# A change to a kernel

A Trainium2 kernel in raw Bass. Each change is traced through the code before it is run; then its result is given, and at the end why.

## The inputs

From the reference program:

~~~python
D_MODEL = 2048
BATCH = 1
SEQ = 256
DEPTH = 1
MOBA_HEADS = 8
MOBA_HEAD_DIM = 128
MOBA_WIDTH = MOBA_HEADS * MOBA_HEAD_DIM
MOBA_BLOCK = 256
MOBA_TOPK = 3
MOBA_Q_CHUNK = 64
PARTIAL_ROPE_DIM = MOBA_HEAD_DIM // 4
MLA_HEADS = 8
MLA_NOPE_DIM = 128
MLA_ROPE_DIM = 64
MLA_V_DIM = 128
MLA_Q_RANK = 512
MLA_KV_RANK = 256
MLA_WIDTH = MLA_HEADS * MLA_V_DIM
MLA_Q_BLOCK = 128
ROPE_THETA = 500000.0
D_FF = -(-8 * D_MODEL // (3 * 256)) * 256
EPS = 1e-6
N_BRANCHES = 2
IN_SIZES = (MOBA_WIDTH, MOBA_WIDTH, MOBA_WIDTH, MLA_Q_RANK, MLA_KV_RANK, MLA_ROPE_DIM, N_BRANCHES * D_MODEL)
IN_COLS = sum(IN_SIZES)
GLA_HEADS = 4
GLA_DK = 128
GLA_DV = 256
GLA_RANK = 16
GLA_TAU = 16.0
GLA_CHUNK = 64
DIFF_HEADS = 4
DIFF_DQK = 128
DIFF_DV = 2 * DIFF_DQK
Q_BLOCK = 128
D_FF_2 = 5632
CONV_W = 3
GLA_QK = GLA_HEADS * GLA_DK
GLA_V = GLA_HEADS * GLA_DV
DIFF_QK = DIFF_HEADS * 2 * DIFF_DQK
DIFF_V = DIFF_HEADS * DIFF_DV
MIX_WIDTH = GLA_V + DIFF_V
IN_COLS_2 = sum(IN_SPLITS)
def setup_inputs(seed=0):
    out = dict(first_inputs(seed))
    for name, value in second_inputs(seed + 1).items():
        if name != "x":
            out[name + "_2"] = value
    return out
def setup_inputs(seed=0):
    import zlib
    import numpy as np
    out = dict(_drawn_inputs(seed))
    spreads = {}
    factors = {'attn_norm': 5.311,
     'q_norm': 8.0,
     'kv_norm': 8.0,
     'b_alpha_2': 2.754,
     'lambda_q1_2': 8.0,
     'conv_b_2': 4.983,
     'ffn_norm': 8.0}
    for name, (base, spread) in spreads.items():
        noise = np.random.default_rng([zlib.crc32(name.encode()), seed]).standard_normal(out[name].shape)
        drawn = base * np.exp(spread * noise) if base else spread * noise
        out[name] = __import__('jax').numpy.asarray(drawn.astype(out[name].dtype))
    for name, factor in factors.items():
        out[name] = (out[name] * factor).astype(out[name].dtype)
    return out
~~~

## The kernel

This version passes the check below. Parts that the changes do not touch are left out, as marked.

~~~python
from contextlib import ExitStack
import numpy as np
import concourse.bass as bass
from concourse import mybir
F32 = mybir.dt.float32
F32R = mybir.dt.float32r
I32 = mybir.dt.int32
ALU = mybir.AluOpType
ACT = mybir.ActivationFunctionType
AX = mybir.AxisListType
ds = bass.ds
P = 128
TT = 2
T = P * TT
W = 512
CK = 2
RING = 4
LEAD = 3
# ... lines 19 to 21 left out
KD = D // P
DT = D // W
DFF = 5632
KF = DFF // P
FT = DFF // W
# ... lines 27 to 31 left out
QKV = 3 * MH * MD
# ... lines 33 to 39 left out
GH, GK, GV, GR = 4, 128, 256, 16
# ... lines 41 to 51 left out
TWO_PI = (6.28125, 0.0019350051879882812, 3.0198494e-07)
MAGIC = 12582912.0
LAMBDA_INIT = 0.2
A0, E0, H0, B0, R0, M0 = 0, 8192, 22528, 26624, 34816, 47104
END = 53200
# ... lines 57 to 62 stand in the diff
    def at(self, k):
        if self.per == 0 or (isinstance(self.i, int) and self.i == 0):
            return self.start + k
        return self.i * self.per + (self.start + k)
    def low(self, k):
        return self.start + k + (self.per * self.i if isinstance(self.i, int) else self.per)
class Chain:
    def __init__(self, eng, sem):
        self.eng, self.sem, self.base, self.k = eng, sem, 0, 0
        self.i, self.i0, self.per = 0, 0, 0
    def loop(self, i, i0, per):
        self.base, self.k = self.base + self.k, 0
        self.i, self.i0, self.per = i, i0, per
    def end(self, turns):
        assert self.k == self.per, f"the body's chain has {self.k} steps, not {self.per}"
        self.base, self.k, self.per = self.base + turns * self.per, 0, 0
    def mark(self, ins):
        ins.then_inc(self.sem, 1)
        self.k += 1
# ... lines 82 to 86 left out
    def step(self, ins):
        self.mark(ins)
        self.join()
def pairs(eng, n):
    yield 0
    if n > 1:
        with eng.Fori(1, n) as i:
            yield i
def due(g, first, period, step, n):
    turn, rest = divmod(g - first - step, period)
# ... lines 97 to 101 left out
def two_blocks(nc, a, out):
    ctx = ExitStack()
    with ctx:
# ... lines 105 to 107 left out
        def sem(name):
            return ctx.enter_context(nc.semaphore(name))
        def at(name, word, shape, dt=F32):
            return nc.alloc_sbuf_tensor_at(name, [P] + shape, dt, offset=base + 4 * word)
# ... lines 112 to 117 stand in the diff
        gates = at("gates", E0, [TT, 2 * D])
        qkv = at("qkv", E0 + 8192, [TT, QKV])
        qm = at("qm", E0 + 8192, [TT, UQ])
        kvm = at("kvm", E0 + 8192 + TT * UQ, [TT, UKV])
# ... lines 122 to 128 left out
        raw = at("raw", R0, [RING, CK, W])
# ... lines 130 to 134 left out
        stg = at("stg", m, [TT, W]); m += 1024
        stg2 = at("stg2", m, [TT, W]); m += 1024
        res = at("res", m, [TT, W])
# ... lines 138 to 187 left out
        ss_h4, ss_h, rs_h = stat(12, 8), stat(20, 2), stat(22, 2)
# ... lines 189 to 199 left out
        acc = [psum(f"acc{j}", [P, TT, W]) for j in range(2)]
        mis = [psum(f"mis{j}", [P, 4, T]) for j in range(2)]
        misf = [x[:, :, :].rearrange("p a b -> p (a b)") for x in mis]
        accf = [x[:, :, :].rearrange("p a b -> p (a b)") for x in acc]
        raw_in = [sem(f"raw_in{j}") for j in range(RING)]
        hi_ready = sem("hi_ready")
        lo_ready = sem("lo_ready")
        chunk_used = sem("chunk_used")
        acc_free = [sem(f"acc_free{j}") for j in range(2)]
        staged = sem("staged")
        turned = sem("turned")
# ... lines 211 to 216 stand in the diff
        o2_half, down2_half = sem("o2_half"), sem("down2_half")
        table_ok = sem("table_ok")
        att_in = sem("att_in")
        att_turned = sem("att_turned")
# ... lines 221 to 229 left out
        rstd_ok = sem("rstd_ok")
# ... lines 231 to 269 left out
        res_in = sem("res_in")
# ... lines 271 to 283 left out
        w_uq, w_ukv = rows_of(a["w_uq"]), rows_of(a["w_ukv"])
        w_a, w_b, w_out = rows_of(a["w_branch_a"]), rows_of(a["w_branch_b"]), rows_of(a["w_out"])
        w_gate, w_up, w_down = rows_of(a["w_gate"]), rows_of(a["w_up"]), rows_of(a["w_down"])
        w_o2, w_f2, w_fo2 = rows_of(a["w_o_2"]), rows_of(a["w_ffn_in_2"]), rows_of(a["w_ffn_out_2"])
        PH = {}
# ... lines 289 to 295 stand in the diff
        n_item = 0
        for name, tiles, k, items in order:
            PH[name] = (n_chunk, n_tile, n_item, k // CK)
            n_chunk += tiles * k // CK
            n_tile += tiles if name != "ga" else 0
            n_item += items
        SQ = dict(x=2, c=3, h=7, f=11, x2=13, m0=17, m1=18, x3=20, g0=24, g1=25)
# ... lines 303 to 308 stand in the diff
            return 2 * (item + 1)
        def needs(c, t):
            if c < RING:
                return HALVES.index((t, c // 2)) + 1
            return HALVES.index((1, c // 2)) + 1
        block = ctx.enter_context(nc.Block())
        @block.sync
        def _(sp):
# ... lines 317 to 320 left out
            def load(n, c, src):
                slot = (n.start + c) % RING
                if n.low(c) >= RING:
                    sp.wait_ge(lo_ready, n.at(c - RING + 1))
                w = src.shape[2]
                sp.dma_start(raw[:, slot, :, 0:w], src).then_inc(raw_in[slot], 16)
            def tile(n, c0, w, col, k, width=W):
                for c in range(k // CK):
                    load(n, c0 + c, w[:, CK * c:CK * c + CK, ds(col, width)])
            def plain(phase, w, col, k, n_pairs):
                n0 = PH[phase][0]
# ... lines 332 to 338 stand in the diff
                            load(n, c, w[:, CK * c:CK * c + CK, ds(col, W)])
                    else:
                        tile(n, 0, w, col + i * (2 * W), k)
                    tile(n, k // CK, w, (col + W) + i * (2 * W), k)
            def couple(phase, w1, w2, col1, col2, k, n_pairs):
                n0 = PH[phase][0]
                per = 2 * k // CK
                for i in pairs(sp, n_pairs):
                    n = Count(n0, i, per)
                    tile(n, 0, w1, col1 + i * W, k)
                    tile(n, k // CK, w2, col2 + i * W, k)
            plain("qkv", w_in, 0, KD, 3)
            plain("gate0", w_in, C_GATE, KD, 2)
            tile(Count(PH["cq"][0]), 0, w_in, C_CQ, KD)
            tile(Count(PH["ckv"][0]), 0, w_in, C_CKV, KD, W_CKV)
            for j in range(3):
                tile(Count(PH["uq"][0]), 2 * j, w_uq, j * W, 4)
            for j in range(4):
                tile(Count(PH["ukv"][0]), j, w_ukv, j * W, 2)
# ... lines 358 to 364 stand in the diff
            sp.wait_ge(lo_ready, PH["ga"][0] - RING + 1)
            sp.dma_start(raw_ga[:, slot, :, 0:GR], w_in2[:, :, C2["ga"]:C2["ga"] + GR]).then_inc(raw_in[slot], 16)
            for j, col in enumerate(BESIDE):
                tile(Count(PH["in2b"][0]), j * PH["in2b"][3], w_in2, col, KD)
            for i in pairs(sp, DT // 2):
                n = Count(PH["o2"][0], i, 2 * KD // CK)
                for j in range(2):
                    col = j * W + i * (2 * W)
# ... lines 373 to 377 left out
            for t in range(TT):
                for j in range(DT):
                    sp.wait_ge(fin_ok, DT * t + j + 1)
                    sp.dma_start(out[0, t * P:(t + 1) * P, j * W:(j + 1) * W],
                                 frow[:, t, j * W:(j + 1) * W]).then_inc(out_done, 16)
            sp.wait_ge(out_done, 16 * DT * TT)
        @block.tensor
        def _(pe):
            def turn(item, src, pair, blocks=4, wait=True):
                if wait:
                    pe.wait_ge(staged, stages(item))
                for kb in range(blocks):
                    for t in range(TT):
                        last = nc.tensor.transpose(mis[pair][:, kb, t * P:(t + 1) * P],
                                                   src[:, t, kb * P:(kb + 1) * P], ident[:, :])
                last.then_inc(turned, 1)
            def tile(n, c0, k, x, tile_no, par, width=W, k0=0, sides=None, hook=None, beside=None):
                for c in range(k // CK):
# ... lines 396 to 399 left out
                    if c == 0 and tile_no.low(0) >= 2:
                        pe.wait_ge(acc_free[par], tile_no.at(0))
                    if sides is not None and c % 2 == 0:
                        pe.wait_ge(side, sides + c // 2 + 1)
                    slot = (n.start + c0 + c) % RING
                    pe.wait_ge(lo_ready, n.at(c0 + c + 1))
                    for kk in range(CK):
                        kb = c * CK + kk
                        for t in range(TT):
# ... lines 409 to 411 left out
                            wh, wl = hi[:, slot, kk, 0:width], lo[:, slot, kk, 0:width]
# ... lines 413 to 415 left out
                    last.then_inc(chunk_used, 1)
            def by_token(n, c0, k, x, tile_no, par, first, halves=None, side_of=None, hook=None, half_done=None):
                last_c = k // CK - 1
                def products(c, t):
                    slot = (n.start + c0 + c) % RING
                    for kk in range(CK):
# ... lines 422 to 425 left out
                        wh, wl = hi[:, slot, kk, :], lo[:, slot, kk, :]
# ... lines 427 to 454 left out
            def tiles_of(tile0, i=0, per=0):
                return Count(tile0 - tile0 % 2, i, per)
            def plain(phase, k, x, n_pairs, sides=None, item=None):
                n0, t0, _, per = PH[phase]
                with pe.Fori(0, n_pairs) as i:
                    n = Count(n0, i, 2 * per)
                    for j in range(2):
                        hook = None
                        if item is not None:
                            hook = {4: lambda j=j: turn(i * 2 + (item + j), stg, 0)}
                        tile(n, j * per, k, x, tiles_of(t0 + j, i, 2), (t0 + j) % 2,
                             sides=sides if j == 0 else None, hook=hook)
            def couple(phase, k, xs, n_pairs, hooks, sides=None, k0=(0, 0)):
                n0, t0, _, per = PH[phase]
                with pe.Fori(0, n_pairs) as i:
                    n = Count(n0, i, 2 * per)
                    for j in range(2):
                        tile(n, j * per, k, xs, tiles_of(t0 + j, i, 2), (t0 + j) % 2, k0=k0[j],
                             sides=sides if j == 0 else None,
                             hook={4: lambda: hooks(i)} if hooks and j == 0 else None)
# ... lines 475 to 566 left out
            n0, t0, _, per = PH["qkv"]
            by_token(Count(n0), 0, KD, xa, tiles_of(t0), t0 % 2, 0, side_of=x_side,
                     hook={(1, 0): lambda: x_item(1), (2, 0): lambda: x_item(2), (3, 0): lambda: x_item(3),
# ... lines 570 to 576 left out
            n0, t0, _, per = PH["gate0"]
# ... lines 578 to 582 left out
            n0, t0, _, per = PH["ckv"]
            tile(Count(n0), 0, KD, xa, tiles_of(t0), t0 % 2, width=W_CKV,
                 hook={4: lambda: turn(i0, stg, 0)})
            n0, t0, _, per = PH["uq"]
            for j in range(3):
                if j == 1:
                    turn(i0 + 1, stg, 0, blocks=2)
                if j == 0:
                    pe.wait_ge(side, i0 + 1)
                tile(Count(n0), 2 * j, 4, ct, tiles_of(t0 + j), (t0 + j) % 2)
            n0, t0, _, per = PH["ukv"]
            pe.wait_ge(side, i0 + 2)
            for j in range(4):
                tile(Count(n0), j, 2, ct, tiles_of(t0 + j), (t0 + j) % 2, k0=4)
            def mla_rope():
                pe.wait_ge(roped, 2)
                for tile_no in (t0 - 2, t0 - 1):
                    pe.wait_ge(acc_free[tile_no % 2], 2 * (tile_no // 2 + 1))
# ... lines 601 to 609 left out
            n0, t0, _, per = PH["gate1"]
# ... lines 611 to 617 left out
            n0, t0, _, per = PH["branch"]
            for i in pairs(pe, DT):
# ... lines 620 to 626 left out
                tile(n, per, 8, xb, tiles_of(t0 + 1, i, 2), (t0 + 1) % 2, k0=8,
                     hook=None if isinstance(i, int) else {0: lambda: turn(i + (i0 - 1), stg, 0)})
            i1 = PH["out"][2]
            n0, t0, _, per = PH["out"]
            tile(Count(n0), 0, KD, xa, tiles_of(t0), t0 % 2, sides=i0,
                 hook={4: lambda: turn(i1 - 1, stg, 0)})
            for j in range(1, DT):
# ... lines 634 to 642 stand in the diff
                 hook={4: lambda: turn(i4 - 1, stg, 0)})
            tile(Count(n0), per, KD, xb, tiles_of(t0 + 1), (t0 + 1) % 2)
            n1 = PH["ga"][0]
            pe.wait_ge(lo_ready, n1 + 1)
            for kb in range(KD):
                o = misf[1][0:GR, 0:T]
                wh, wl = (x[:, n1 % RING, kb, 0:GR] for x in (hi_ga, lo_ga))
# ... lines 650 to 652 left out
            last.then_inc(chunk_used, 1)
# ... lines 654 to 658 left out
            n0, t0, _, per = PH["in2b"]
            def evicted(tile_no):
                pe.wait_ge(acc_free[tile_no % 2], 2 * (tile_no // 2 + 1))
            def gla_steps(g):
                h = due(g, GLA_FIRST, GLA_PERIOD, 0, GH)
                if h is not None:
                    if h == 0:
                        pe.wait_ge(side, i4)
# ... lines 667 to 781 left out
        def _(act):
# ... lines 783 to 785 left out
            def split(n, c, width=W):
                slot = (n.start + c) % RING
                act.wait_ge(raw_in[slot], landed(n, c))
                if n.low(c) >= RING:
                    act.wait_ge(chunk_used, n.at(c - RING + 1))
                nc.scalar.activation(hi[:, slot, :, 0:width], raw[:, slot, :, 0:width], ACT.Copy)\
                    .then_inc(hi_ready, 1)
            def root(k, dst):
                act.wait_ge(var_ok, k + 1)
                nc.scalar.activation(dst, dst, ACT.Sqrt).then_inc(root_ok, 1)
            def side_hi(item, dst, kb, gain=None, pair=0, blocks=4):
                act.wait_ge(turned, item + 1)
                if gain is None:
                    for half in range(2):
                        last = nc.scalar.activation(dst[0][:, ds(kb + 2 * half, 2), :],
                                                    mis[pair][:, 2 * half:2 * half + 2, :], ACT.Copy)
                else:
                    for j in range(blocks):
                        last = nc.scalar.activation(dst[0][:, ds(kb + j, 1), :], mis[pair][:, j:j + 1, :],
                                                    ACT.Copy, scale=gain[j])
                last.then_inc(hi_side, 1)
            def results(n, c):
                act.wait_ge(chunk_used, n.at(c + 1))
# ... lines 809 to 813 left out
            def keep(item, ss4, j):
                act.wait_ge(staged, stages(item) - 1)
                for t in range(TT):
                    last = square(stg[:, t, :], stg2[:, t, :], ss4[:, 4 * t + j:4 * t + j + 1])
                last.then_inc(squares, 1)
                nc.scalar.activation(hres[:, :, j * W:(j + 1) * W], stg[:, :, :], ACT.Copy).then_inc(staged, 1)
# ... lines 820 to 894 left out
            n0, t0, _, per = PH["gate0"]
# ... lines 896 to 917 left out
            for c in range(6):
                if c == LEAD:
# ... lines 920 to 927 left out
                    act.wait_ge(rstd_ok, 2)
# ... lines 929 to 942 left out
            n0, t0, _, per = PH["gate1"]
            n = Count(n0)
            for c in range(4 * per):
# ... lines 946 to 951 left out
                if c == MLA_FIRST:
                    act.wait_ge(krt_turned, 1)
                    nc.scalar.activation(qrt[:, :, :], mis[0][:, :, :], ACT.Copy)
                    nc.scalar.activation(krt[:, :, :], mis[1][:, 0:2, :], ACT.Copy).then_inc(krt_in, 1)
# ... lines 956 to 970 left out
            i1 = PH["out"][2]
            n0, t0, _, per = PH["out"]
            for j in range(DT):
                for c in range(per):
                    if c == LEAD and j > 0:
                        keep(i1 + j - 1, ss_h4, j - 1)
                    if c == 7 and j == 0:
                        side_hi(i1 - 1, xa, 4 * (DT - 1))
                    if c == 7 and j > 0:
# ... lines 980 to 1010 stand in the diff
            n0, t0, _, per = PH["in2a"]
            n = Count(n0)
            for c in range(2 * per):
                if c == LEAD:
                    keep(i3 + DT - 1, ss_f4, DT - 1)
                    root(3, rs_f)
# ... lines 1017 to 1022 left out
                if c == per + 4:
                    root(4, rs_x2)
                    act.wait_ge(rstd_ok, 5)
# ... lines 1026 to 1029 left out
            act.wait_ge(raw_in[n1 % RING], landed(Count(n1), 0))
            act.wait_ge(chunk_used, n1 - RING + 1)
# ... lines 1032 to 1034 left out
            def gla_steps(g):
# ... lines 1036 to 1054 left out
                for half in range(2):
                    h = due(g, GLA_FIRST, GLA_PERIOD, 5 + half, GH)
                    if h is not None:
                        act.wait_ge(gl_dec, 2 * h + half + 1)
                        gx = g_x[:, 4 * half:4 * half + 4, :].rearrange("p a b -> p (a b)")
                        chain.step(nc.scalar.activation(gx, gx, ACT.Abs))
                        nc.scalar.activation(gx, gx, ACT.Exp, scale=-1.0 / 16.0).then_inc(gl_exp, 1)
# ... lines 1062 to 1065 left out
            def silu(par, col):
                for t in range(TT):
                    nc.scalar.activation(sig[:, t, col:col + W], acc[par][:, t, :], ACT.Silu,
                                         scale=rs_in2[:, t:t + 1]).then_inc(acc_free[par], 1)
# ... lines 1070 to 1194 left out
        def _(dve):
            chain = Chain(dve, dve_chain)
            V = nc.vector
            def split(n, c, width=W):
                slot = (n.start + c) % RING
                dve.wait_ge(hi_ready, n.at(c + 1))
                V.tensor_tensor(lo[:, slot, :, 0:width], raw[:, slot, :, 0:width],
                                hi[:, slot, :, 0:width].bitcast(F32), ALU.subtract).then_inc(lo_ready, 1)
# ... lines 1203 to 1209 left out
            def norm4(k, ss4, ss, rs, after):
                dve.wait_ge(squares, after)
                chain.step(V.tensor_reduce(ss, ss4.rearrange("p (t j) -> p t j", t=TT), AX.X, ALU.add))
                norm(k, ss, rs, D, 0)
            def side_lo(item, dst, kb, gain=None, pair=0, blocks=4):
                dve.wait_ge(hi_side, item + 1)
                if gain is None:
                    for half in range(2):
                        last = V.tensor_tensor(dst[1][:, ds(kb + 2 * half, 2), :],
                                               mis[pair][:, 2 * half:2 * half + 2, :],
                                               dst[0][:, ds(kb + 2 * half, 2), :].bitcast(F32), ALU.subtract)
                else:
                    for j in range(blocks):
                        last = V.scalar_tensor_tensor(dst[1][:, ds(kb + j, 1), :], mis[pair][:, j:j + 1, :], gain[j],
                                                      dst[0][:, ds(kb + j, 1), :].bitcast(F32), ALU.mult, ALU.subtract)
                last.then_inc(side, 1)
            def results(n, c):
                dve.wait_ge(chunk_used, n.at(c + 1))
# ... lines 1228 to 1395 left out
            n0, t0, _, per = PH["gate1"]
# ... lines 1397 to 1404 left out
            def gated(par, dst, col):
                for t in range(TT):
                    V.tensor_tensor(dst[:, t, :], acc[par][:, t, :], gates[:, t, ds(col, W)], ALU.mult)\
                        .then_inc(acc_free[par], 1)
            def mix(tile_b, col):
                par = (t0 + 1) % 2
                gated(par, stg2, col)
                dve.wait_ge(acc_free[par], tile_b.at(2))
                V.tensor_tensor(stg[:, :, :], stg[:, :, :], stg2[:, :, :], ALU.add).then_inc(staged, 2)
            even = t0 - t0 % 2
            odd = (t0 + 1) - (t0 + 1) % 2
            for i in pairs(dve, DT):
                n = Count(n0, i, 2 * per)
                first = isinstance(i, int)
                for c in range(2 * per):
# ... lines 1420 to 1426 left out
                    if c == 7:
                        if first:
                            for par in range(2):
                                dve.wait_ge(acc_free[par], 2 * ((t0 + 1 - par) // 2))
# ... lines 1431 to 1433 left out
            def add(item, n, c, par, old):
                results(n, c)
                for t in range(TT):
                    V.tensor_tensor(stg[:, t, :], acc[par][:, t, :], old[:, t, :], ALU.add).then_inc(acc_free[par], 1)
                V.engine_nop().then_inc(staged, 1)
            i1 = PH["out"][2]
            n0, t1, _, per = PH["out"]
            for j in range(DT):
                for c in range(per):
# ... lines 1443 to 1445 left out
                    if c == LEAD and j > 0:
                        dve.wait_ge(res_in, 16 * j)
# ... lines 1448 to 1453 left out
            n0, t0, i2, per = PH["ffn"]
            def swiglu(n, gate_tiles):
                par = (t0 + 1) % 2
                dve.wait_ge(acc_free[t0 % 2], gate_tiles)
                results(n, -1)
                for t in range(TT):
# ... lines 1460 to 1490 stand in the diff
            n0, t0, _, per = PH["in2a"]
            n = Count(n0)
            for c in range(2 * per):
                if c == LEAD:
                    add(i3 + DT - 1, n, -1, (t0 - 1) % 2, hres[:, :, (DT - 1) * W:])
                    norm4(3, ss_f4, ss_f, rs_f, SQ["f"])
                if c == 7:
                    side_lo(i3 + DT - 1, xb, 12, [gfin[:, q:q + 1] for q in range(12, 16)])
                for t in range(TT):
                    if c == per + t:
                        dve.wait_ge(gbc_in, 16)
                        dve.wait_ge(staged, stages(i3 + DT - 1))
                        V.scalar_tensor_tensor(hres[:, t, :], hres[:, t, :], rs_f[:, t:t + 1],
                                               gfbc[:, :], ALU.mult, ALU.mult).then_inc(x2_ok, 1)
                if c == per + 4:
                    dve.wait_ge(squares, SQ["x2"])
                    V.tensor_scalar(rs_x2, ss_x2, 1.0 / D, EPS, ALU.mult, ALU.add).then_inc(var_ok, 1)
                    dve.wait_ge(root_ok, 5)
                    chain.step(V.reciprocal(rs_x2, rs_x2))
                    V.tensor_tensor(rs_in2, rs_x2, rs_f, ALU.mult).then_inc(rstd_ok, 1)
                    dve.wait_ge(rstd_ok, 5)
# ... lines 1512 to 1517 left out
            V.tensor_tensor(lo_ga[:, n1 % RING, :, 0:GR], raw_ga[:, n1 % RING, :, 0:GR],
                            hi_ga[:, n1 % RING, :, 0:GR].bitcast(F32), ALU.subtract).then_inc(lo_ready, 1)
            n0, t0, i4, per = PH["in2b"]
            def gla_steps(g):
                h = due(g, GLA_FIRST, GLA_PERIOD, 14, GH)
                if h is not None:
                    dve.wait_ge(gl_sq, h + 1)
                    V.tensor_copy(proj2[:, :, C2["gv"] + h * GV:C2["gv"] + (h + 1) * GV],
                                  misf[1][:, 0:2 * GV].rearrange("p (t e) -> p t e", t=TT)).then_inc(gl_out, 1)
# ... lines 1527 to 1884 left out
~~~

## The check

Each version is built for the chip and then run in the instruction-level simulator with its race detector on. The run must end, and the outputs must be finite and agree with the reference within bounds. A version can fail by a data race, a semaphore race, a deadlock, NaN or inf, wrong values, a read of memory that it has not written, or a refusal by the build. The simulator fills memory that was never written with NaN and refuses most reads of bytes that still belong to an earlier tile.

## Change 1, to the kernel above

~~~diff
--- before.py
+++ after.py
@@ -57,6 +57,13 @@
 V_ATT, V_Q, V_KV, V_FFN, V_FIN, V_PRE2, V_PRE3, V_BAL, V_GLA, V_DIF, V_ROWS = 0, 16, 20, 22, 38, 54, 70, 86, 90, 92, 94
 V_CW, V_CB = 94, 94 + 3 * KF
 V_ALL = V_CB + KF
+F_KIND = "SPPSPSPP"
+F_S = (0, 3, 5)
+F_SLOT = (0, 1, 3, 5, 2, 4)
+F_FIRST = 1
+F_NEW = FT - F_FIRST
+F_PER = 2 * KD // CK
+FD, FE, FF_, FG = 0, 1, 2, 3
 class Count:
     def __init__(self, start, i=0, per=0):
         self.start, self.i, self.per = start, i, per
@@ -112,6 +119,18 @@
         xa = [at("xa_hi", A0, [KD, T], F32R), at("xa_lo", A0 + 4096, [KD, T], F32R)]
         xb = [at("xb_hi", B0, [KD, T], F32R), at("xb_lo", B0 + 4096, [KD, T], F32R)]
         ff = [at("ff_hi", A0, [KF, T], F32R), at("ff_lo", A0 + KF * T, [KF, T], F32R)]
+        ff_raw = at("ff_raw", A0, [KF, T])
+        ff_lo = at("ff_in_place_lo", A0, [KF, T], F32R)
+        ff_hi = at("ff_top_hi", A0 + KF * T, [KF, T], F32R)
+        f0 = A0 + KF * T
+        xf = at("xf", f0, [3, 2, 4, P], F32R)
+        xf_raw = at("xf_raw", f0, [3, 2, 4, P])
+        tf = at("tf", f0 + 3072, [2, 2, 3, W], F32R)
+        tf_raw = at("tf_raw", f0 + 3072, [2, 2, 3, W])
+        dsum = at("dsum", f0 + 9216, [TT, W])
+        usum = at("usum", f0 + 10240, [TT, W])
+        wf = at("wf", R0, [6, 2, CK, W], F32R)
+        wf_raw = at("wf_raw", R0, [6, 2, CK, W])
         xin = at("xin", H0, [TT, D])
         hres = at("hres", H0, [TT, D])
         ct = [at("ct_hi", H0 + 1024, [6, T], F32R), at("ct_lo", H0 + 1024 + 6 * T, [6, T], F32R)]
@@ -211,6 +230,13 @@
         hi_side = sem("hi_side")
         side = sem("side")
         x_in = [sem(f"x_in{j}") for j in range(8)]
+        f_in = [sem(f"f_in{j}") for j in range(6)]
+        f_hi, f_lo, f_used = sem("f_hi"), sem("f_lo"), sem("f_used")
+        t1_ok, t2_ok, t3_ok, t4_ok = sem("t1_ok"), sem("t2_ok"), sem("t3_ok"), sem("t4_ok")
+        t_hi, t_lo, t_used = sem("t_hi"), sem("t_lo"), sem("t_used")
+        xf_sum, xf_hi, xf_lo = sem("xf_sum"), sem("xf_hi"), sem("xf_lo")
+        p1_out, v_ok, x_ok, u_ok, y_ok = sem("p1_out"), sem("v_ok"), sem("x_ok"), sem("u_ok"), sem("y_ok")
+        tile_sum, gate_ok, ff_out = sem("tile_sum"), sem("gate_ok"), sem("ff_out")
         x_turned, x_hi_ok, x_side = sem("x_turned"), sem("x_hi_ok"), sem("x_side")
         x3_staged, x3_turned = sem("x3_staged"), sem("x3_turned")
         x3_hi_ok, x3_side = sem("x3_hi_ok"), sem("x3_side")
@@ -289,7 +315,7 @@
         order = [
             ("qkv", 6, KD, 0), ("gate0", 4, KD, 0), ("cq", 1, KD, 1), ("ckv", 1, KD, 1),
             ("uq", 3, 4, 0), ("ukv", 4, 2, 0),
-            ("gate1", 4, KD, 0), ("branch", 8, 8, 4), ("out", 4, KD, 4), ("ffn", 2 * FT, KD, FT),
+            ("gate1", 4, KD, 0), ("branch", 8, 8, 4), ("out", 4, KD, 4), ("ffn", 2 * F_FIRST, KD, FT),
             ("down", 4, KF, 4), ("in2a", 2, KD, 0), ("ga", 1, CK, 0), ("in2b", NB, KD, 4),
             ("o2", 4, KD, 0), ("ffn2", 2 * FT, KD, FT), ("down2", 4, KF, 0)]
         n_chunk = n_tile = 0
@@ -303,6 +329,14 @@
         X_AT = {2: (1,), 4: (2, 3), 5: (4, 5), 6: (6, 7)}
         def half_bank(h):
             return misf[h // 2 % 2][:, h % 2 * W:(h % 2 + 1) * W]
+        def f_chunk(i, k, h):
+            return F_PER * (i - F_FIRST) + 2 * k + h
+        def f_slot(c):
+            return F_SLOT[c % 6]
+        def f_set(i, k):
+            return len(F_S) * (i - F_FIRST) + F_S.index(k)
+        F_END = F_PER * F_NEW
+        F_OLD = PH["ffn"][0] + F_PER * F_FIRST
         def gains(row, n=4):
             return [vec[:, row + q:row + q + 1] for q in range(n)]
         def stages(item):
@@ -332,7 +366,10 @@
                 per = 2 * k // CK
                 for i in pairs(sp, n_pairs):
                     n = Count(n0, i, per)
-                    if phase == "qkv" and isinstance(i, int):
+                    if phase == "down" and isinstance(i, int):
+                        for c in range(RING, k // CK):
+                            load(n, c, w[:, CK * c:CK * c + CK, ds(col, W)])
+                    elif phase == "qkv" and isinstance(i, int):
                         for c in range(k // CK):
                             for h in ((0,), (1,), (), (2, 3), (4, 5), (6, 7), (), ())[c]:
                                 x_half(h)
@@ -358,7 +395,27 @@
             plain("gate1", w_in, C_GATE + D, KD, 2)
             couple("branch", w_a, w_b, 0, 0, 8, DT)
             plain("out", w_out, 0, KD, 2)
-            couple("ffn", w_gate, w_up, 0, 0, KD, FT)
+            couple("ffn", w_gate, w_up, 0, 0, KD, F_FIRST)
+            def ffn_chunk(i, k, h):
+                c = f_chunk(i, k, h)
+                if c < 2:
+                    sp.wait_ge(lo_ready, F_OLD)
+                elif c < 4:
+                    sp.wait_ge(chunk_used, F_OLD - 2)
+                elif c < 6:
+                    sp.wait_ge(chunk_used, F_OLD)
+                else:
+                    sp.wait_ge(f_used, c - 6 + 1)
+                src = (w_gate, w_up)[h][:, CK * k:CK * k + CK, i * W:(i + 1) * W]
+                sp.dma_start(wf_raw[:, f_slot(c), 1, :, :], src).then_inc(f_in[f_slot(c)], 16)
+            for i in range(F_FIRST, FT):
+                for k in range(KD // CK):
+                    for h in range(2):
+                        ffn_chunk(i, k, h)
+            for c in range(RING):
+                sp.wait_ge(f_used, F_END - 2 if c < 2 else F_END - 3)
+                sp.dma_start(raw[:, (PH["down"][0] + c) % RING, :, :], w_down[:, CK * c:CK * c + CK, 0:W])\
+                    .then_inc(raw_in[(PH["down"][0] + c) % RING], 16)
             plain("down", w_down, 0, KF, 2)
             plain("in2a", w_in2, 0, KD, 1)
             slot = PH["ga"][0] % RING
@@ -634,9 +691,84 @@
                 tile(Count(n0), j * per, KD, xa, tiles_of(t0 + j), (t0 + j) % 2,
                      hook={4: lambda j=j: turn(i1 + j - 1, stg, 0)})
             i2 = PH["ffn"][2]
-            couple("ffn", KD, xb, FT, lambda i: turn(i + (i2 - 1), stg, 0), sides=i1)
+            n0, t0, _, per = PH["ffn"]
+            tile(Count(n0), 0, KD, xb, tiles_of(t0), t0 % 2, sides=i1, hook={4: lambda: turn(i2 - 1, stg, 0)})
+            tile(Count(n0), per, KD, xb, tiles_of(t0 + 1), (t0 + 1) % 2)
+            par = t0 % 2
+            bank_p1, bank_q7 = misf[0][:, 0:W], misf[0][:, W:2 * W]
+            bank_q5, bank_q6 = misf[1][:, 0:W], misf[1][:, W:2 * W]
+            c11, c21 = acc[par][:, 0, :], acc[par][:, 1, :]
+            c12, c22 = acc[1 - par][:, 0, :], acc[1 - par][:, 1, :]
+            def xp(kb, t):
+                return [xb[j][:, kb, t * P:(t + 1) * P] for j in range(2)]
+            def product(o, x, wh, wl, first, end):
+                nc.tensor.matmul(o, x[0], wh, start=first, stop=False)
+                nc.tensor.matmul(o, x[0], wl, start=False, stop=False)
+                return nc.tensor.matmul(o, x[1], wh, start=False, stop=end)
+            def strassen(i, k):
+                ca, cb, g = f_chunk(i, k, 0), f_chunk(i, k, 1), f_set(i, k)
+                first, end = k == F_S[0], k == F_S[-1]
+                sa, sb, st, q = f_slot(ca), f_slot(cb), g % 2, F_S.index(k)
+                b11, b21 = ([wf[:, sa, p, kk, :] for p in range(2)] for kk in range(2))
+                t3, b22 = ([wf[:, sb, p, kk, :] for p in range(2)] for kk in range(2))
+                t1, t2, t4 = ([tf[:, st, p, j, :] for p in range(2)] for j in range(3))
+                form = [[xf[:, q, p, j, :] for p in range(2)] for j in range(4)]
+                a11, a12, a22 = xp(2 * k, 0), xp(2 * k + 1, 0), xp(2 * k + 1, 1)
+                old = i - F_FIRST
+                pe.wait_ge(f_lo, ca + 1)
+                if first and old:
+                    pe.wait_ge(p1_out, old)
+                product(bank_p1, a11, *b11, first, end)
+                if not first:
+                    product(c11, a12, *b21, False, False).then_inc(f_used, 1)
+                pe.wait_ge(f_lo, cb + 1)
+                if i == F_FIRST:
+                    pe.wait_ge(xf_lo, q + 1)
+                if first and old:
+                    pe.wait_ge(x_ok, old)
+                last = product(bank_q7, form[FD], *t3, first, end)
+                if not first:
+                    last = product(c12, form[FG], *b22, False, False)
+                    last.then_inc(f_used, 1)
+                pe.wait_ge(t_lo, g + 1)
+                if first and old:
+                    pe.wait_ge(y_ok, old)
+                    pe.wait_ge(ff_out, old)
+                product(bank_q5, form[FE], *t1, first, end)
+                last = product(bank_q6, form[FF_], *t2, first, end)
+                if first:
+                    if old:
+                        pe.wait_ge(tile_sum, 4 * old)
+                    else:
+                        pe.wait_ge(acc_free[par], 2 * (t0 // 2 + 1))
+                    product(c11, a12, *b21, True, False).then_inc(f_used, 1)
+                    if not old:
+                        pe.wait_ge(acc_free[1 - par], 2 * ((t0 + 1) // 2 + 1))
+                    product(c12, form[FG], *b22, True, False).then_inc(f_used, 1)
+                product(c21, a22, *t4, first, False).then_inc(t_used, 1)
+            def plain_pair(i, k):
+                first, end = k == F_KIND.index("P"), k == KD // CK - 1
+                for h, (o0, o1) in enumerate(((c11, c21), (c12, c22))):
+                    c = f_chunk(i, k, h)
+                    pe.wait_ge(f_lo, c + 1)
+                    for kk in range(CK):
+                        w2 = [wf[:, f_slot(c), p, kk, :] for p in range(2)]
+                        product(o0, xp(2 * k + kk, 0), *w2, False, end and kk == 1)
+                        last = product(o1, xp(2 * k + kk, 1), *w2, first and h == 1 and kk == 0, end and kk == 1)
+                    last.then_inc(f_used, 1)
+            for i in range(F_FIRST, FT):
+                for k in range(KD // CK):
+                    if k == KD // CK - 1:
+                        pe.wait_ge(y_ok, i - F_FIRST + 1)
+                        turn(i2 + i - 1, stg, 1)
+                    if F_KIND[k] == "S":
+                        strassen(i, k)
+                    else:
+                        plain_pair(i, k)
             i3 = PH["down"][2]
-            plain("down", KF, ff, 2, sides=i2, item=i3 - 1)
+            pe.wait_ge(tile_sum, 4 * F_NEW)
+            pe.wait_ge(ff_out, F_NEW)
+            plain("down", KF, [ff_hi, ff_lo], 2, sides=i2, item=i3 - 1)
             i4 = PH["in2b"][2]
             n0, t0, _, per = PH["in2a"]
             tile(Count(n0), 0, KD, xb, tiles_of(t0), t0 % 2, sides=i3,
@@ -980,31 +1112,103 @@
                         side_hi(i1 + j - 1, xb, 4 * (j - 1), gains(V_FFN + 4 * (j - 1)))
                     split(Count(n0), j * per + c)
             n0, t0, i2, per = PH["ffn"]
-            for i in pairs(act, FT):
-                n = Count(n0, i, 2 * per)
-                first = isinstance(i, int)
-                for c in range(2 * per):
-                    if c == LEAD and first:
-                        keep(i2 - 1, ss_h4, DT - 1)
-                        root(2, rs_h)
-                    if c == 7 and first:
-                        side_hi(i2 - 1, xb, 4 * (DT - 1), gains(V_FFN + 12))
-                        act.wait_ge(rstd_ok, 3)
-                    if c == 7 and not first:
-                        side_hi(i + (i2 - 1), ff, i * 4 - 4)
-                    if c == per + LEAD:
-                        results(n, per - 1)
-                        for t in range(TT):
-                            nc.scalar.activation(stg2[:, t, :], acc[t0 % 2][:, t, :], ACT.Silu,
-                                                 scale=rs_h[:, t:t + 1]).then_inc(acc_free[t0 % 2], 1)
-                    split(n, c)
+            n = Count(n0)
+            def x_form_hi(q):
+                act.wait_ge(xf_sum, q + 1)
+                nc.scalar.activation(xf[:, q, 0, :, :], xf_raw[:, q, 1, :, :], ACT.Copy).then_inc(xf_hi, 1)
+            for c in range(2 * per):
+                if c == LEAD:
+                    keep(i2 - 1, ss_h4, DT - 1)
+                    root(2, rs_h)
+                if c == 7:
+                    side_hi(i2 - 1, xb, 4 * (DT - 1), gains(V_FFN + 12))
+                    act.wait_ge(rstd_ok, 3)
+                if c == per + LEAD:
+                    results(n, per - 1)
+                    for t in range(TT):
+                        nc.scalar.activation(stg2[:, t, :], acc[t0 % 2][:, t, :], ACT.Silu,
+                                             scale=rs_h[:, t:t + 1]).then_inc(acc_free[t0 % 2], 1)
+                if c in (10, 12, 14):
+                    x_form_hi((c - 10) // 2)
+                split(n, c)
+            def f_hi_of(i, k, h):
+                c = f_chunk(i, k, h)
+                act.wait_ge(f_in[f_slot(c)], 16 * (c // 6 + 1))
+                if c < 4:
+                    act.wait_ge(chunk_used, F_OLD - (2 if c >= 2 else RING))
+                if F_KIND[k] == "S" and h == 1:
+                    act.wait_ge(t3_ok, f_set(i, k) + 1)
+                nc.scalar.activation(wf[:, f_slot(c), 0, :, :], wf_raw[:, f_slot(c), 1, :, :], ACT.Copy)\
+                    .then_inc(f_hi, 1)
+            def t_hi_of(i, k):
+                g = f_set(i, k)
+                act.wait_ge(t4_ok, g + 1)
+                nc.scalar.activation(tf[:, g % 2, 0, :, :], tf_raw[:, g % 2, 1, :, :], ACT.Copy).then_inc(t_hi, 1)
+            def gates_on(i):
+                act.wait_ge(tile_sum, 4 * (i - F_FIRST) + 2)
+                for t in range(TT):
+                    last = nc.scalar.activation(dsum[:, t, :], dsum[:, t, :], ACT.Silu, scale=rs_h[:, t:t + 1])
+                last.then_inc(gate_ok, 1)
+            def ff_copy(m):
+                act.wait_ge(turned, i2 + m + 1)
+                for half in range(2):
+                    last = nc.scalar.activation(ff_raw[:, 4 * m + 2 * half:4 * m + 2 * half + 2, :],
+                                                mis[1][:, 2 * half:2 * half + 2, :], ACT.Copy)
+                last.then_inc(ff_out, 1)
+            def ff_split_hi(m):
+                act.wait_ge(ff_out, m + 1)
+                nc.scalar.activation(ff_hi[:, 4 * m:4 * m + 4, :], ff_raw[:, 4 * m:4 * m + 4, :], ACT.Copy)\
+                    .then_inc(hi_side, 1)
+            def first_chunks(i):
+                f_hi_of(i, 0, 0)
+                f_hi_of(i, 0, 1)
+                f_hi_of(i, 1, 0)
+                t_hi_of(i, 0)
+            first_chunks(F_FIRST)
+            f_hi_of(F_FIRST, 1, 1)
+            f_hi_of(F_FIRST, 2, 0)
+            for i in range(F_FIRST, FT):
+                if i > F_FIRST:
+                    gates_on(i - 1)
+                f_hi_of(i, 2, 1)
+                f_hi_of(i, 3, 0)
+                f_hi_of(i, 3, 1)
+                f_hi_of(i, 4, 0)
+                t_hi_of(i, 3)
+                f_hi_of(i, 4, 1)
+                f_hi_of(i, 5, 0)
+                f_hi_of(i, 5, 1)
+                f_hi_of(i, 6, 0)
+                t_hi_of(i, 5)
+                for k, h in ((6, 1), (7, 0), (7, 1)):
+                    f_hi_of(i, k, h)
+                act.wait_ge(t_used, f_set(i, F_S[-1]) + 1)
+                if i > F_FIRST + 0:
+                    act.wait_ge(staged, stages(i2 + i - 1))
+                nc.scalar.activation(dsum[:, 0, :], misf[0][:, 0:W], ACT.Copy).then_inc(p1_out, 1)
+                if i < FT - 1:
+                    first_chunks(i + 1)
+                else:
+                    ff_split_hi(0)
+                    ff_split_hi(1)
+                ff_copy(i - 1)
+                if i < FT - 1:
+                    f_hi_of(i + 1, 1, 1)
+                    f_hi_of(i + 1, 2, 0)
             n0, t0, i3, per = PH["down"]
             for j in range(DT):
                 for c in range(per):
+                    if j == 0:
+                        if c < RING:
+                            act.wait_ge(f_used, F_END - (1 if c < 2 else 4))
+                        if c == LEAD:
+                            gates_on(FT - 1)
+                        if c % 2 == 0 and c // 2 + 2 < FT - 1:
+                            ff_split_hi(c // 2 + 2)
                     if c == LEAD and j > 0:
                         keep(i3 + j - 1, ss_f4, j - 1)
-                    if c == 7 and j == 0:
-                        side_hi(i3 - 1, ff, 4 * (FT - 1))
+                    if c == 19 and j == 0:
+                        side_hi(i3 - 1, [ff_hi, ff_lo], 4 * (FT - 1))
                     if c == 7 and j > 0:
                         side_hi(i3 + j - 1, xb, 4 * (j - 1), [gfin[:, 4 * j - 4 + q:4 * j - 3 + q] for q in range(4)])
                     split(Count(n0), j * per + c)
@@ -1460,31 +1664,151 @@
                     V.scalar_tensor_tensor(stg[:, t, :], acc[par][:, t, :], rs_h[:, t:t + 1], stg2[:, t, :],
                                            ALU.mult, ALU.mult).then_inc(acc_free[par], 1)
                 V.engine_nop().then_inc(staged, 2)
-            for i in pairs(dve, FT):
-                n = Count(n0, i, 2 * per)
-                first = isinstance(i, int)
-                for c in range(2 * per):
-                    if c == LEAD and first:
-                        dve.wait_ge(res_in, 16 * DT)
-                        add(i2 - 1, n, -1, (t0 - 1) % 2, res)
-                        norm4(2, ss_h4, ss_h, rs_h, SQ["h"])
-                    if c == LEAD and not first:
-                        swiglu(n, i * 2 + (t0 - t0 % 2))
-                    if c == 7 and first:
-                        side_lo(i2 - 1, xb, 4 * (DT - 1), gains(V_FFN + 12))
-                    if c == 7 and not first:
-                        side_lo(i + (i2 - 1), ff, i * 4 - 4)
-                    split(n, c)
-            tg = t0 - t0 % 2 + 2 * FT
+            n = Count(n0)
+            def x_forms(q):
+                k = F_S[q]
+                tmp = usum[:, 0, :].rearrange("p (a b) -> p a b", a=2)
+                chain.step(V.tensor_tensor(tmp, xb[0][:, 2 * k:2 * k + 2, :].bitcast(F32),
+                                           xb[1][:, 2 * k:2 * k + 2, :].bitcast(F32), ALU.add))
+                a11, a21 = (tmp[:, 0, t * P:(t + 1) * P] for t in range(2))
+                a12, a22 = (tmp[:, 1, t * P:(t + 1) * P] for t in range(2))
+                out = [xf_raw[:, q, 1, j, :] for j in range(4)]
+                chain.mark(V.tensor_tensor(out[FD], a21, a11, ALU.subtract))
+                chain.step(V.tensor_tensor(out[FE], a21, a22, ALU.subtract))
+                chain.step(V.tensor_tensor(out[FF_], a22, out[FD], ALU.subtract))
+                V.tensor_tensor(out[FG], a12, out[FF_], ALU.subtract).then_inc(xf_sum, 1)
+            def x_form_lo(q):
+                dve.wait_ge(xf_hi, q + 1)
+                V.tensor_tensor(xf[:, q, 1, :, :], xf_raw[:, q, 1, :, :], xf[:, q, 0, :, :].bitcast(F32), ALU.subtract)\
+                    .then_inc(xf_lo, 1)
+            for c in range(2 * per):
+                if c == LEAD:
+                    dve.wait_ge(res_in, 16 * DT)
+                    add(i2 - 1, n, -1, (t0 - 1) % 2, res)
+                    norm4(2, ss_h4, ss_h, rs_h, SQ["h"])
+                if c == 7:
+                    side_lo(i2 - 1, xb, 4 * (DT - 1), gains(V_FFN + 12))
+                if c in (9, 11, 13):
+                    x_forms((c - 9) // 2)
+                if c in (11, 13, 15):
+                    x_form_lo((c - 11) // 2)
+                split(n, c)
+            def sums(i, k):
+                ca, cb, g = f_chunk(i, k, 0), f_chunk(i, k, 1), f_set(i, k)
+                sa, sb, st = f_slot(ca), f_slot(cb), g % 2
+                dve.wait_ge(f_in[sa], 16 * (ca // 6 + 1))
+                dve.wait_ge(f_in[sb], 16 * (cb // 6 + 1))
+                if g >= 2:
+                    dve.wait_ge(t_used, g - 1)
+                b11, b21 = (wf_raw[:, sa, 1, kk, :] for kk in range(2))
+                b12, b22 = (wf_raw[:, sb, 1, kk, :] for kk in range(2))
+                f1, f2, f4 = (tf_raw[:, st, 1, j, :] for j in range(3))
+                V.tensor_tensor(f1, b11, b12, ALU.add).then_inc(t1_ok, 1)
+                V.tensor_tensor(b12, b12, b22, ALU.add).then_inc(t3_ok, 1)
+                yield
+                dve.wait_ge(t1_ok, g + 1)
+                V.tensor_tensor(f2, f1, b22, ALU.add).then_inc(t2_ok, 1)
+                dve.wait_ge(t2_ok, g + 1)
+                V.tensor_tensor(f4, f2, b21, ALU.add).then_inc(t4_ok, 1)
+                yield
+            def f_lo_of(i, k, h):
+                c = f_chunk(i, k, h)
+                dve.wait_ge(f_hi, c + 1)
+                V.tensor_tensor(wf[:, f_slot(c), 1, :, :], wf_raw[:, f_slot(c), 1, :, :],
+                                wf[:, f_slot(c), 0, :, :].bitcast(F32), ALU.subtract).then_inc(f_lo, 1)
+            def t_lo_of(i, k):
+                g = f_set(i, k)
+                dve.wait_ge(t_hi, g + 1)
+                V.tensor_tensor(tf[:, g % 2, 1, :, :], tf_raw[:, g % 2, 1, :, :],
+                                tf[:, g % 2, 0, :, :].bitcast(F32), ALU.subtract).then_inc(t_lo, 1)
+            def strassen(i, k):
+                for _ in sums(i, k):
+                    pass
+                dve.wait_ge(t4_ok, f_set(i, k) + 1)
+                f_lo_of(i, k, 0)
+                f_lo_of(i, k, 1)
+                t_lo_of(i, k)
+            def middle(i):
+                old = i - F_FIRST
+                dve.wait_ge(p1_out, old + 1)
+                V.tensor_tensor(usum[:, 0, :], misf[1][:, W:2 * W], dsum[:, 0, :], ALU.subtract).then_inc(v_ok, 1)
+                dve.wait_ge(v_ok, old + 1)
+                V.tensor_tensor(dsum[:, 1, :], misf[0][:, W:2 * W], usum[:, 0, :], ALU.add).then_inc(x_ok, 1)
+                V.tensor_tensor(usum[:, 0, :], misf[1][:, 0:W], usum[:, 0, :], ALU.add).then_inc(u_ok, 1)
+            def middle_end(i):
+                dve.wait_ge(x_ok, i - F_FIRST + 1)
+                V.tensor_tensor(usum[:, 1, :], misf[1][:, 0:W], dsum[:, 1, :], ALU.add).then_inc(y_ok, 1)
+            def finish(i):
+                par = t0 % 2
+                dve.wait_ge(f_used, f_chunk(i, KD // CK - 1, 1) + 1)
+                dve.wait_ge(y_ok, i - F_FIRST + 1)
+                V.tensor_tensor(dsum[:, 0, :], acc[par][:, 0, :], dsum[:, 0, :], ALU.add).then_inc(tile_sum, 1)
+                V.tensor_tensor(dsum[:, 1, :], acc[par][:, 1, :], dsum[:, 1, :], ALU.subtract).then_inc(tile_sum, 1)
+                for t in range(TT):
+                    V.tensor_tensor(usum[:, t, :], acc[1 - par][:, t, :], usum[:, t, :], ALU.add).then_inc(tile_sum, 1)
+            def gated_up(i):
+                dve.wait_ge(gate_ok, i - F_FIRST + 1)
+                dve.wait_ge(tile_sum, 4 * (i - F_FIRST + 1))
+                for t in range(TT):
+                    V.scalar_tensor_tensor(stg[:, t, :], usum[:, t, :], rs_h[:, t:t + 1], dsum[:, t, :],
+                                           ALU.mult, ALU.mult).then_inc(staged, 1)
+            def ff_split_lo(m):
+                dve.wait_ge(hi_side, i2 + m + 1)
+                V.tensor_tensor(ff_lo[:, 4 * m:4 * m + 4, :], ff_raw[:, 4 * m:4 * m + 4, :],
+                                ff_hi[:, 4 * m:4 * m + 4, :].bitcast(F32), ALU.subtract).then_inc(side, 1)
+            strassen(F_FIRST, 0)
+            f_lo_of(F_FIRST, 1, 0)
+            dve.wait_ge(acc_free[t0 % 2], 2 * (t0 // 2 + 1))
+            results(Count(F_OLD), -1)
+            for t in range(TT):
+                V.scalar_tensor_tensor(stg[:, t, :], acc[(t0 + 1) % 2][:, t, :], rs_h[:, t:t + 1], stg2[:, t, :],
+                                       ALU.mult, ALU.mult).then_inc(acc_free[(t0 + 1) % 2], 1)
+            V.engine_nop().then_inc(staged, 2)
+            for i in range(F_FIRST, FT):
+                f_lo_of(i, 1, 1)
+                f_lo_of(i, 2, 0)
+                if i > F_FIRST:
+                    gated_up(i - 1)
+                f_lo_of(i, 2, 1)
+                strassen(i, 3)
+                f_lo_of(i, 4, 0)
+                f_lo_of(i, 4, 1)
+                strassen(i, 5)
+                for k in (6, 7):
+                    f_lo_of(i, k, 0)
+                    f_lo_of(i, k, 1)
+                middle(i)
+                if i < FT - 1:
+                    more = sums(i + 1, 0)
+                    next(more)
+                    middle_end(i)
+                    next(more)
+                    dve.wait_ge(t4_ok, f_set(i + 1, 0) + 1)
+                    f_lo_of(i + 1, 0, 0)
+                    f_lo_of(i + 1, 0, 1)
+                    f_lo_of(i + 1, 1, 0)
+                    t_lo_of(i + 1, 0)
+                    finish(i)
+                else:
+                    middle_end(i)
+                    ff_split_lo(0)
+                    ff_split_lo(1)
             n0, t1, i3, per = PH["down"]
             for j in range(DT):
                 for c in range(per):
-                    if c == LEAD and j == 0:
-                        swiglu(Count(n0), tg)
+                    if j == 0:
+                        if c < RING:
+                            dve.wait_ge(f_used, F_END - (0 if c < 2 else 4))
+                        if c == LEAD - 1:
+                            finish(FT - 1)
+                        if c % 2 == 0 and c // 2 + 2 < FT - 1:
+                            ff_split_lo(c // 2 + 2)
+                        if c == LEAD:
+                            gated_up(FT - 1)
                     if c == LEAD and j > 0:
                         add(i3 + j - 1, Count(n0), j * per - 1, (t1 + j - 1) % 2, hres[:, :, (j - 1) * W:j * W])
-                    if c == 7 and j == 0:
-                        side_lo(i3 - 1, ff, 4 * (FT - 1))
+                    if c == 19 and j == 0:
+                        side_lo(i3 - 1, [ff_hi, ff_lo], 4 * (FT - 1))
                     if c == 7 and j > 0:
                         side_lo(i3 + j - 1, xb, 4 * (j - 1), [gfin[:, 4 * j - 4 + q:4 * j - 3 + q] for q in range(4)])
                     split(Count(n0), j * per + c)
~~~

### Trace

1. Hunks in order.
   - Constants: F_FIRST=1, F_NEW=10, F_PER=16, and slot map (0,1,3,5,2,4).
   - New SBUF views: ff_raw, ff_lo and ff_hi, xf, tf, dsum, usum, wf.
   - 27 semaphores.
   - "ffn" shrinks to 2 tiles.
   - Helper indices.
   - SP: the chunk loads and the first four "down" chunks.
   - PE: strassen, plain_pair, and turn into mis[1].
   - ACT: f_hi, t_hi, gates, ff copies and splits.
   - DVE: x forms, sums, lo parts, middle, finish, gated_up.

2. Space. KF*T = 44*256 = 11264 words.
   - ff_raw is 0..11264 and ff_hi 11264..22528, which is H0 exactly.
   - f0=11264: xf 3072 to 14336, tf 6144 to 20480, dsum to 21504, usum to 22528.
   - wf is 6*2*2*512 = 12288 words from 34816 to 47104 = M0.
   - Everything lies inside the old ff and ring ranges. The placement of hi and lo is left out; the slot waits fit raw, hi, lo at 4096 words each. The names "ff_lo" and "ff_in_place_lo" differ.

3. Numbering. Chunks before ffn: 48+32+8+8+6+4+32+32+32 = 202, so F_OLD=218 and "down" starts at 218. Tiles before: t0=35, par=1. "down" starts at tile 37, with the parity it had under 22 tiles. Tile 37 waits `acc_free[1]` for 36, and tile 35 leaves 36. The strassen waits `2 * (t0 // 2 + 1)` = 36 and 38 match tiles 35 and 36.

4. Does handing the ring over overwrite live bytes? The last old chunks 214..217 use ring slots 2,3,0,1. wf chunks 0 and 1 go to wf slots 0 and 1 (raw 0..3) after lo_ready 218. Chunks 2 and 3 go to slots 3 and 5 (hi and lo of ring slots 2,3) after chunk_used 216. Chunks 4 and 5 go to slots 2 and 4 after 218. Each wait covers its last user. Later loads wait `f_used` c-5, meaning that chunk c-6 in the same slot is used.

5. Back to the ring at "down". Chunks 156..159 sit in slots 0,1,3,5; 154 and 155 in 2 and 4. Down's c=0,1 load raw 2,3 (slot 1, chunk 157) at f_used 158. c=2,3 load raw 0,1 (slot 0) at 157. ACT's hi waits 159 and 156 against needs of 159 and 155. DVE's lo waits 160 and 156 against 160 and 156. Covered.

6. Is the algebra right? With gate and up as column blocks, the code forms FD=a21-a11, FE=a21-a22, FF=a11-a21+a22, FG=a12-FF, and t1=b11+b12, t2=t1+b22, t3=b12+b22, t4=t2+b21. This is Winograd's scheme with A' = [[-a11,a12],[-a21,a22]] and B' = [[-b11,b12],[b21,-b22]]. It yields C11=P1+a12·b21, C12=FG·b22+Q5+Q6-P1, C21=a22·t4-(Q6+Q7-P1), C22=Q5+Q6+Q7-P1. The code has v=Q6-P1, x=Q7+v, u=Q5+v, y=Q5+x, and finish adds P1, subtracts x, adds u and y. All four agree; plain pairs accumulate in the same banks.

7. Accumulation flags. k=0,3,5 are S. P1, Q7, Q5 and Q6 each own one bank: start at k=0, stop at k=5. c11, c21 and c12 start at k=0. c22 starts at k=1 through `first and h == 1 and kk == 0`. The PSUM skill page says first_mm clears its whole bank × quadrants; every group here is a full bank, so no other sum is clobbered.

8. In-place T3: `V.tensor_tensor(b12, b12, b22, ALU.add)` follows f1, which reads b12 on the same queue. Could ACT read the old b12? f_hi_of with h==1 on an S chunk waits t3_ok. f2 waits t1_ok and f4 waits t2_ok, so the same-engine read-after-write hazard the Vector page measures has its wait. f_lo overwrites b21 only after t4_ok.

9. Sum order on ACT and DVE. ACT's f_hi order is (0,0),(0,1),(1,0),(1,1),(2,0)… to (7,1), then the next i. DVE's f_lo order is identical, so counts name chunks truly. tf has two sets: sums waits t_used g-1, freeing set g-2.

10. X forms at first ffn tile pair: DVE at c=9,11,13, ACT at c=10,12,14, DVE lo at c=11,13,15. Each wait points to an earlier step of the other queue. Blocks read reach kb 11; the last xb write at c=7 is kb 12..15. FF reads FD after a chain step. tmp lies in usum, first reused in middle(1).

11. Hang check for i=1. Before k=7 PE waits y_ok 1. DVE reaches middle_end after p1_out and the first part of sums(2,0). That part needs chunks 16 and 17, whose slots free with chunks 10 and 11 (k=5), already issued. ACT posts p1_out after t_used of k=5 and the hi parts of k=6,7, whose slots freed at chunks 6..9. No cycle.

12. Turn of i=2. strassen(2,0) holds ca until `tile_sum` 4. finish(1) follows t_lo(2,0), which needs chunk 18 (freed by chunk 12) but no use of chunk 16. `ff_out` 1 comes from ff_copy(0), after first_chunks(2) and the turn. gates_on(1) follows finish(1); gated_up(1) follows that; the turn at k=7 of i=2 then finds staged. A middle turn repeats this.

13. PSUM reuse. turn writes both banks of mis[1]; y_ok covers Q6 and Q5 reads. Next Q5 waits ff_out. Next P1 waits p1_out, Q7 waits x_ok, acc waits tile_sum. ACT's P1 copy and DVE's Q reads use different banks, so the collision warning is not met. Each DVE op has one PSUM input.

14. dsum and usum. ACT's P1 copy waits staged of the previous gated_up, the last reader of dsum. usum is read and rewritten by DVE only. Does finish in "down" pick the wrong bank through closure t0? The header unpacks `n0, t1, i3, per`, so DVE's t0 stays 35.

15. Last trip and "down".
   - ff_split_hi(0),(1) overwrite xf after t_used of the last set.
   - m=2..9 at c=0..14 overwrite xf, tf and, at c=14, dsum. By then split(13) waited for chunk_used of down chunk 9, whose lo part DVE made after gated_up(10) at c=3.
   - usum is overwritten at c=19.
   - gates_on(10) at ACT c=3 waits tile_sum 38 from finish at DVE c=2, which needs no hi chunk past 0 and 1.
   - PE's turn at chunk 4 precedes the side_hi at c=19; PE needs that side count at c=20. No cycle.

16. The removed `tg` and still-used names in lines left out cannot be checked; the total semaphore count cannot be formed either. The printed "ffn2" order still has 2*FT tiles and untouched helpers.

17. Weighing: no fault followed. The riskiest new access is ff_split_hi(9) over dsum, closed by `act.wait_ge(chunk_used, n.at(c - RING + 1))`. The forecast is a pass, with residual doubt on unseen lines.

Verdict before the run: it passes the check (chance of passing: 80 in 100).

### Result

The version deadlocked.

~~~text
DeadlockException: Deadlock detected!
simulate(): machine quiescent with 41 timeline(s) still parked — deadlock:
  core 0 I-1099: parked on SemWait { wait: SyncWait { sync_type: semaphore, id: 105, ant_name: Some("lo_ready"), wait_mode: sem_ge_imm, wait_value: Some(263), wait_reg: None }, receive_overhead_ns: 0 }
  core 0 I-13102: parked on SemWait { wait: SyncWait { sync_type: semaphore, id: 102, ant_name: Some("raw_in2"), wait_mode: sem_ge_imm, wait_value: Some(1056), wait_reg: None }, receive_overhead_ns: 4 }
  core 0 I-16377: parked on SemWait { wait: SyncWait { sync_type: semaphore, id: 104, ant_name: Some("hi_ready"), wait_mode: sem_ge_imm, wait_value: Some(263), wait_reg: None }, receive_overhead_ns: 7 }
[cut]
~~~

## Trying a fix

The printed part of the message, which is cut, has three parked waits. `raw_in2` at 1056 = 16 * 66 and `hi_ready` at 263 both belong to chunk 262 = 218 + 44, the first chunk of the second "down" pair. The `lo_ready` wait at 263 fits `n.at(c - RING + 1)` on the sync queue with c = 4, when c should start at 0 and wait for 259. The value is an immediate, so `Fori(1, 2)`, with one trip, likely yields the integer 1. The new line `if phase == "down" and isinstance(i, int):` then takes the second pair too and starts at `RING`. Chunks 262 to 265 are never loaded, and chunk 266 waits for the lo part of 262. The branch must be limited to pair 0, whose first four chunks are preloaded. "qkv" has three pairs, so its loop has two trips.

~~~diff
--- before.py
+++ after.py
@@ -367,5 +367,5 @@
                 for i in pairs(sp, n_pairs):
                     n = Count(n0, i, per)
-                    if phase == "down" and isinstance(i, int):
+                    if phase == "down" and isinstance(i, int) and i == 0:
                         for c in range(RING, k // CK):
                             load(n, c, w[:, CK * c:CK * c + CK, ds(col, W)])
~~~

Pair 0 still skips its four preloaded chunks; pair 1 goes to `tile(n, 0, w, col + i * (2 * W), k)`, which loads chunk 262 after `lo_ready` 259 and uses the second pair's columns. The sync queue then issues all 88 chunks, matching the counts of the other engines. No space or semaphore is added. The risk is a race or wrong value that the deadlock hid, in the new products or in later phases, including unseen lines; a pass is more likely than not. Chance of passing: 82 in 100.

The patched version passed the check.

The pass confirms that the index of `Fori(1, 2)` is a plain int other than 0: with any other index, `and i == 0` would change nothing in the loads. The try could only infer this, since `Fori` is not printed. The patch cures the fault, adds no wait and gives up no part of the change. The patched version was not run on a chip. No other printed place needs the same mend.

## Why change 1 failed

A branch that skips loads is right only for the pair whose chunks were loaded beforehand. An integer index does not single out that pair, because `pairs` also yields an integer from a loop of one trip. Before the change every "down" pair went through `tile(n, 0, w, col + i * (2 * W), k)`, which starts at the pair's first chunk and is right for an integer index or a register. A chip would stall too: chunk 262 is never loaded, and the next load that raises `raw_in2`, that of chunk 266, itself waits for the lo part of chunk 262 (not run).

The trace in hindsight. No step visited SP's changed branch for the second pair. Step 1 reduced it to "the first four "down" chunks", and step 5 traced only those four, then closed with "Covered". Step 15 went on to the last consumers of the first tile. No step asked for which pairs `isinstance(i, int)` holds.

The printed code gave hints, though it does not show what `Fori` yields. `Count.at` tests `isinstance(self.i, int) and self.i == 0`, and `Count.low` computes `self.per * self.i if isinstance(self.i, int)`; both allow an int index that is not 0. The new branch also loads at `col` without `i * (2 * W)`, a second sign that it suits only i = 0.

Step 17's pass fell with this. The recounted numbers hold: chunk 218 as start, tile 35, the 27 semaphores, and the ring handover waits of step 5.

To carry over. When a change adds a first-trip special case keyed on the index being a Python int, run it for every call's trip count, above all a remainder loop of one trip, and count that each chunk is loaded exactly once.
